# Two transformer blocks mixing attention, convolution, pooling and gated feed-forward layers

A Trainium2 kernel in Tile, and a series of changes to it. Each change is traced through the code, then its result is given.

The host packs every weight matrix into units of up to sixteen 128 by 128 blocks, and `emit_all` walks the units in four ticks each. `prefetch` loads a unit by DMA, `split_hi` on ScalarE and `split_lo` on VectorE turn each half of it into a float32r high part and its remainder, and TensorE accumulates the products in the four `acc` PSUM tiles. Work that follows a finished accumulator is filed by tick in `posts` and `extras`, and generators in `running` advance one step per tick. The residual `X`, the split activations `A` and the shared `mix` and `stg` buffers stay in SBUF. Dependency tracking on the tiles orders writers and readers across engines, and the buffer counts of the pools decide when a slot is taken again.

## The inputs

The reference program's inputs, by name, type and shape:

~~~text
x: float32 [1, 256, 2048]
mem: float32 [1, 256, 2048]
g_mix: float32 [1, 2048]
g_mem: float32 [1, 2048]
w_in: float32 [1, 2048, 3584]
conv_w: float32 [1, 3, 768]
pool_w: float32 [1, 4, 192, 192]
pool_scale: float32 [1, 768]
w_kv: float32 [1, 2048, 1024]
w_out: float32 [1, 2048, 2048]
g_ffn: float32 [1, 2048]
w_up: float32 [1, 2048, 11264]
ffn_conv_w: float32 [1, 3, 11264]
ffn_conv_b: float32 [1, 11264]
w_down: float32 [1, 5632, 2048]
g_final: float32 [2048]
norm_attn_2: float32 [1, 2048]
w_in_2: float32 [1, 2048, 6144]
lambda_qk_2: float32 [1, 4, 64]
subln_2: float32 [1, 128]
w_out_2: float32 [1, 2048, 2048]
norm_ffn_2: float32 [1, 2048]
w_gate_2: float32 [1, 2048, 5632]
w_up_2: float32 [1, 2048, 5632]
w_down_2: float32 [1, 5632, 2048]
norm_final_2: float32 [2048]
~~~

## The kernel

This version passes the check below.

~~~python
import math
from contextlib import ExitStack
import numpy as np
import concourse.bass as bass
import concourse.tile as tile
from concourse import mybir
from concourse._compat import with_exitstack
F32 = mybir.dt.float32
F32R = mybir.dt.float32r
I32 = mybir.dt.int32
AF = mybir.ActivationFunctionType
ALU = mybir.AluOpType
AX = mybir.AxisListType
PSUM = bass.MemoryType.PSUM
P = 128
D = 2048
S = 256
KT = D // P
DC = 768
DFF = 5632
FT = DFF // P
PARTS = ((0, 16), (16, 30), (30, 44))
UB = 16
EPS = 1e-6
SUBLN_EPS = 1e-5
WINDOWS = (2, 4, 8, 16)
PAD = 16
POOL_PAIRS = ((0, (0, 1)), (1, (0, 1, 2)), (2, (1, 2)), (3, (3, 4)), (4, (3, 4, 5)), (5, (4, 5)))
GAINS = ("g_mix", "g_mem", "g_ffn", "g_final", "norm_attn_2", "norm_ffn_2", "norm_final_2")
C_CONVW = 16 * len(GAINS)
C_PSCALE = C_CONVW + 18
C_FCW = C_PSCALE + 6
C_FCB = C_FCW + 3 * 2 * FT
C_SUBLN = C_FCB + 2 * FT
NCOL = C_SUBLN + 1
K_IDENT = 0
K_INVK = K_IDENT + P
K_PTBL = K_INVK + 6
K_COSA = K_PTBL + 6 * PAD
K_SINA = K_COSA + S
K_COSB = K_SINA + S
K_SINB = K_COSB + S
K_BIAS = K_SINB + S
NK = K_BIAS + 2 * S
def _rope_table(rot):
    inv = np.float32(500000.0) ** (-np.arange(0, rot, 2, dtype=np.float32) / np.float32(rot))
    ang = inv.astype(np.float32)[:, None] * np.arange(S, dtype=np.float32)[None, :]
    return np.cos(ang), np.sin(ang)
def late_order(ms, ks, late=2):
    ms, ks = list(ms), list(ks)
    if not late:
        return [(m, k) for m in ms for k in ks]
    both = [(m, k) for part in (ks[:-late], ks[-late:]) for m in ms[:2] for k in part]
    return both + [(m, k) for m in ms[2:] for k in ks]
def constants():
    k = np.zeros((P, NK), np.float32)
    k[:, K_IDENT:K_IDENT + P] = np.eye(P, dtype=np.float32)
    for j in range(6):
        for p in range(P):
            w = WINDOWS[(j * P + p) // 192]
            k[p, K_INVK + j] = 1.0 / w
            k[p, K_PTBL + j * PAD:K_PTBL + (j + 1) * PAD] = 1.0 / np.minimum(np.arange(PAD) + 1.0, w)
    c, s = _rope_table(32)
    k[:, K_COSA:K_COSA + S] = 1.0
    k[0:16, K_COSA:K_COSA + S] = c
    k[16:32, K_COSA:K_COSA + S] = c
    k[0:16, K_SINA:K_SINA + S] = -s
    k[16:32, K_SINA:K_SINA + S] = s
    c, s = _rope_table(16)
    k[:, K_COSB:K_COSB + S] = 1.0
    for b in (0, 64):
        k[b:b + 8, K_COSB:K_COSB + S] = c
        k[b + 8:b + 16, K_COSB:K_COSB + S] = c
        k[b:b + 8, K_SINB:K_SINB + S] = -s
        k[b + 8:b + 16, K_SINB:K_SINB + S] = s
    i = np.arange(S)
    d = np.abs(i[:, None] - i[None, :])
    n = (d <= 64).astype(np.float64) + (d % 4 == 0) + (d % 16 == 0)
    bias = np.where(n > 0, np.log(np.maximum(n, 1.0)), -1e30).astype(np.float32)
    k[:, K_BIAS:] = bias.reshape(2, P, S).transpose(1, 0, 2).reshape(P, 2 * S)
    return k
@with_exitstack
def tile_two_blocks(ctx: ExitStack, tc: tile.TileContext, a: dict, out: bass.AP):
    nc = tc.nc
    pool = lambda name, bufs, **kw: ctx.enter_context(tc.tile_pool(name=name, bufs=bufs, **kw))
    cst = pool("cst", 1)
    wraw_p = pool("wraw", 3)
    whi_p = pool("whi", 4)
    wlo_p = pool("wlo", 4)
    big = pool("big", 1)
    t1 = pool("t1", 14)
    qk_p = pool("qk", 6)
    t2 = pool("t2", 4)
    pl_p = pool("pl", 1)
    sm = pool("sm", 4)
    acc_p = pool("acc", 4, space=PSUM)
    s_p = pool("s_ps", 2, space=PSUM)
    m_p = pool("m_ps", 2, space=PSUM)
    kc = cst.tile([P, NK], F32, name="kc")
    vec = cst.tile([P, NCOL], F32, name="vec")
    ones = cst.tile([P, P], F32, name="ones")
    ident = kc[:, K_IDENT:K_IDENT + P]
    X = big.tile([P, KT, S], F32, name="X")
    A = big.tile([P, KT, 2 * S], F32R, name="A")
    def gain(name, kt):
        c = GAINS.index(name) * KT + kt
        return vec[:, c:c + 1]
    def col(c):
        return vec[:, c:c + 1]
    units = []
    posts = {}
    extras = {}
    running = []
    def post(t, fn):
        posts.setdefault(t, []).append(fn)
    def extra(t, fn):
        extras.setdefault(t, []).append(fn)
    def stage(t):
        for g in running[:]:
            if next(g, running) is running:
                running.remove(g)
        for fn in posts.pop(t, ()):
            g = fn()
            if g is not None and next(g, running) is not running:
                running.append(g)
    raws = {}
    halves = {}
    HB = UB * P // 2
    def prefetch(i):
        if i < len(units) and i not in raws:
            src, width, _ = units[i]
            raw = wraw_p.tile([P, UB * P], F32, tag="raw", name=f"raw{i}")
            pieces = 4 if i == 0 else 1
            n = width // pieces
            for q in range(pieces):
                nc.sync.dma_start(raw[:, q * n:(q + 1) * n], src[:, q * n:(q + 1) * n])
            raws[i] = raw
    def split_hi(j):
        i, second = divmod(j, 2)
        c0 = HB * second
        if i >= len(units) or c0 >= units[i][1]:
            return
        n = min(units[i][1] - c0, HB)
        hi = whi_p.tile([P, HB], F32R, tag="hi", name=f"hi{j}")
        nc.scalar.activation(hi[:, :n], raws[i][:, c0:c0 + n], AF.Copy)
        halves[j] = (hi, None)
    def split_lo(j):
        i, second = divmod(j, 2)
        c0 = HB * second
        if i >= len(units) or c0 >= units[i][1]:
            return
        n = min(units[i][1] - c0, HB)
        hi = halves[j][0]
        lo = wlo_p.tile([P, HB], F32R, tag="lo", name=f"lo{j}")
        nc.vector.tensor_tensor(out=lo[:, :n], in0=raws[i][:, c0:c0 + n], in1=hi[:, :n].bitcast(F32), op=ALU.subtract)
        halves[j] = (hi, lo)
    def weights(i, c0, c1):
        j = 2 * i + c0 // HB
        hi, lo = halves[j]
        c = slice(c0 % HB, (c1 - 1) % HB + 1)
        return hi[:, c], lo[:, c]
    def add_unit(src, width, emit):
        units.append((src, width, emit))
        return len(units) - 1
    def ws_units(src, blocks, done, ready=0):
        accs = {}
        for u in range(0, len(blocks), UB):
            part = blocks[u:u + UB]
            def emit(i, q, part=part):
                for b, (m, mov, st, sp) in list(enumerate(part))[4 * q:4 * q + 4]:
                    if st:
                        accs[m] = acc_p.tile([P, 2 * S], F32, tag="acc", name="acc")
                    hi, lo = weights(i, b * P, (b + 1) * P)
                    a, x = accs[m], mov()
                    if not sp:
                        nc.tensor.matmul(a, lhsT=hi, rhs=x, start=st, stop=False)
                    nc.tensor.matmul(a[:, S:], lhsT=lo, rhs=x[:, :S], start=False, stop=False)
                    if sp:
                        nc.tensor.matmul(a, lhsT=hi, rhs=x, start=st, stop=True)
            i = add_unit(src[u // UB], len(part) * P, emit)
            for b, (m, _, _, sp) in enumerate(part):
                if sp:
                    post(max(4 * i + b // 4 + 1, ready), lambda m=m: done(m, accs.pop(m)))
    act_movs = [lambda kt=kt: A[:, kt, :] for kt in range(KT)]
    def full_blocks(ms, movs, late=2):
        n = len(movs)
        return [(m, movs[k], k == 0, k == n - 1) for m, k in late_order(ms, range(n), late)]
    def vs_units(src, act, done, ready=0):
        accs = []
        for g in range(KT // 4):
            def emit(i, b, g=g):
                if g == 0 and b == 0:
                    for _ in range(2):
                        ac = acc_p.tile([P, 512], F32, tag="acc", name="acc")
                        accs.append(ac)
                kt = 4 * g + b
                x = act()[:, kt, :]
                hi, lo = weights(i, b * 512, (b + 1) * 512)
                for t in range(2):
                    xh, xl = x[:, t * P:(t + 1) * P], x[:, S + t * P:S + (t + 1) * P]
                    nc.tensor.matmul(accs[t], lhsT=xh, rhs=hi, start=kt == 0, stop=False)
                    nc.tensor.matmul(accs[t], lhsT=xh, rhs=lo, start=False, stop=False)
                    nc.tensor.matmul(accs[t], lhsT=xl, rhs=hi, start=False, stop=kt == KT - 1)
            i = add_unit(src[g], UB * P, emit)
        for t in range(2):
            post(max(4 * i + 4, ready) + t, lambda t=t: done(t, accs[t]))
    def rsqrt_small(src, n, scale, eps):
        v = sm.tile([P, n], F32, tag=f"rs_v{n}", name="rs_v")
        ib = sm.tile([P, n], I32, tag=f"rs_i{n}", name="rs_i")
        y = sm.tile([P, n], F32, tag=f"rs_y{n}", name="rs_y")
        t = sm.tile([P, n], F32, tag=f"rs_t{n}", name="rs_t")
        nc.vector.tensor_scalar(out=v, in0=src, scalar1=scale, scalar2=eps, op0=ALU.mult, op1=ALU.add)
        nc.vector.tensor_scalar(out=ib, in0=v.bitcast(I32), scalar1=1, scalar2=None, op0=ALU.logical_shift_right)
        nc.vector.tensor_scalar(out=y.bitcast(I32), in0=ib, scalar1=-1.0, scalar2=float(0x5F3759DF),
                                op0=ALU.mult, op1=ALU.add)
        for _ in range(3):
            nc.vector.tensor_tensor(out=t, in0=y, in1=y, op=ALU.mult)
            nc.vector.scalar_tensor_tensor(out=t, in0=t, scalar=-0.5, in1=v, op0=ALU.mult, op1=ALU.mult)
            nc.vector.scalar_tensor_tensor(out=y, in0=t, scalar=1.5, in1=y, op0=ALU.add, op1=ALU.mult)
        return y
    class Norm:
        def __init__(self, name, n=KT):
            self.sq = big.tile([P, S], F32, tag="sq", name=f"sq_{name}", bufs=1)
            self.R = big.tile([P, S], F32, tag="R", name=f"R_{name}", bufs=2)
            self.n, self.of = 0, n
        def add(self, x):
            self.n += 1
            if self.n == 1:
                nc.scalar.activation(self.sq, x, AF.Square)
                return
            q = t1.tile([P, S], F32, tag="t", name="sqt")
            nc.scalar.activation(q, x, AF.Square)
            if self.n < self.of:
                nc.gpsimd.tensor_tensor(out=self.sq, in0=self.sq, in1=q, op=ALU.add)
            else:
                self.last = q
        def columns(self, dst):
            for t in range(2):
                x = slice(t * P, (t + 1) * P)
                nc.tensor.matmul(dst[:, t:t + 1], lhsT=self.sq[:, x], rhs=ones[:, 0:1], start=True, stop=False)
                nc.tensor.matmul(dst[:, t:t + 1], lhsT=self.last[:, x], rhs=ones[:, 0:1], start=False, stop=True)
        def sums(self):
            self.ps = m_p.tile([P, 512], F32, tag="m", name="nps")
            self.columns(self.ps)
        def solve(self):
            self.r = rsqrt_small(self.ps[:, 0:2], 2, 1.0 / D, EPS)
            self.dg = t1.tile([P, 2, P], F32, tag="t", name="dg")
            for t in range(2):
                nc.vector.tensor_scalar(out=self.dg[:, t, :], in0=ident, scalar1=self.r[:, t:t + 1], scalar2=None,
                                        op0=ALU.mult)
        def spread(self):
            self.ps2 = m_p.tile([P, 512], F32, tag="m", name="nps2")
            nc.tensor.matmul(self.ps2[:, :S], lhsT=ones, rhs=self.dg.rearrange("p a b -> p (a b)"),
                             start=True, stop=True)
        def keep(self):
            nc.scalar.activation(self.R, self.ps2[:, :S], AF.Copy)
        def at(self, t):
            extra(t + 2, self.sums)
            post(t + 3, self.solve)
            extra(t + 7, self.spread)
            post(t + 8, self.keep)
            return t + 8
    class TwoNorms(Norm):
        def __init__(self, name):
            super().__init__(name)
            self.inner = Norm.__new__(Norm)
            self.inner.sq = big.tile([P, S], F32, tag="sq2", name=f"sq2_{name}", bufs=1)
            self.inner.n, self.inner.of = 0, KT
            self.R1 = self.inner.sq
        def sums(self):
            self.ps = m_p.tile([P, 512], F32, tag="m", name="nps")
            self.columns(self.ps)
            self.inner.columns(self.ps[:, 2:])
        def solve(self):
            r1 = rsqrt_small(self.ps[:, 2:4], 2, 1.0 / D, EPS)
            ms = sm.tile([P, 2], F32, tag="ms", name="ms")
            nc.vector.tensor_tensor(out=ms, in0=self.ps[:, 0:2], in1=r1, op=ALU.mult)
            nc.vector.tensor_tensor(out=ms, in0=ms, in1=r1, op=ALU.mult)
            r2 = rsqrt_small(ms, 2, 1.0 / D, EPS)
            self.r = sm.tile([P, 2], F32, tag="r12", name="r12", bufs=1)
            nc.vector.tensor_tensor(out=self.r, in0=r1, in1=r2, op=ALU.mult)
            self.dg = t2.tile([P, 2, 2, P], F32, tag="t2", name="dg2")
            for n, r in enumerate((self.r, r1)):
                for t in range(2):
                    nc.vector.tensor_scalar(out=self.dg[:, n, t, :], in0=ident, scalar1=r[:, t:t + 1], scalar2=None,
                                            op0=ALU.mult)
        def spread(self):
            self.ps2 = m_p.tile([P, 512], F32, tag="m", name="nps2")
            nc.tensor.matmul(self.ps2, lhsT=ones, rhs=self.dg.rearrange("p n a b -> p (n a b)"), start=True, stop=True)
        def keep(self):
            nc.scalar.activation(self.R, self.ps2[:, :S], AF.Copy)
            nc.scalar.activation(self.R1, self.ps2[:, S:], AF.Copy)
    def put_act(kt, g, x, a):
        hi = a[:, kt, :S]
        nc.vector.tensor_scalar(out=hi, in0=x, scalar1=g, scalar2=None, op0=ALU.mult)
        nc.vector.scalar_tensor_tensor(out=a[:, kt, S:], in0=x, scalar=g, in1=hi.bitcast(F32),
                                       op0=ALU.mult, op1=ALU.subtract)
    def put_pair(hl, src, scale=None):
        h = hl[:, :S]
        if scale is None:
            nc.scalar.activation(h, src, AF.Copy)
            yield
            nc.vector.tensor_tensor(out=hl[:, S:], in0=src, in1=h.bitcast(F32), op=ALU.subtract)
        else:
            nc.scalar.activation(h, src, AF.Copy, scale=scale)
            yield
            nc.vector.scalar_tensor_tensor(out=hl[:, S:], in0=src, scalar=scale, in1=h.bitcast(F32),
                                           op0=ALU.mult, op1=ALU.subtract)
    def whole(acc, dst=None):
        z = t1.tile([P, S], F32, tag="t", name="z")
        nc.scalar.activation(z, acc[:, S:], AF.Copy)
        yield
        nc.vector.tensor_tensor(out=z if dst is None else dst, in0=acc[:, :S], in1=z, op=ALU.add)
        return z if dst is None else dst
    def scaled(acc, R, dst=None):
        z = yield from whole(acc)
        d = z if dst is None else dst
        nc.vector.tensor_tensor(out=d, in0=z, in1=R, op=ALU.mult)
        return d
    def scores(q, k, parts=(slice(0, P),)):
        ps = [s_p.tile([P, 2, S], F32, tag="s", name="s_ps") for _ in parts]
        for t in range(2):
            for c, pp in enumerate(parts):
                nc.tensor.matmul(ps[c][:, t, :], lhsT=q[pp, t * P:(t + 1) * P], rhs=k[pp, :], start=True, stop=True)
        return ps
    def softmax(src, scale, normalise=True):
        mx = sm.tile([P, 2], F32, tag="mx", name="mx")
        nc.vector.tensor_reduce(out=mx, in_=src, op=ALU.max, axis=AX.X, negate=True)
        if scale != 1.0:
            nc.vector.tensor_scalar(out=mx, in0=mx, scalar1=scale, scalar2=None, op0=ALU.mult)
        yield
        p = t2.tile([P, 2, S], F32, tag="t2", name="probs")
        su = sm.tile([P, 2], F32, tag="su", name="su")
        for t in range(2):
            nc.scalar.activation(p[:, t, :], src[:, t, :], AF.Exp, bias=mx[:, t:t + 1], scale=scale,
                                 accum_out=su[:, t:t + 1])
        yield
        rs = sm.tile([P, 2], F32, tag="rsu", name="rsu")
        nc.vector.reciprocal(out=rs, in_=su)
        if normalise:
            for t in range(2):
                nc.scalar.activation(p[:, t, :], p[:, t, :], AF.Copy, scale=rs[:, t:t + 1])
        return p, rs
    def head_times(t0, s0, s1, s2, s3, s4, s5):
        extra(t0, s0)
        post(t0 + 2, s1)
        extra(t0 + 6, s2)
        post(t0 + 8, s3)
        extra(t0 + 9, s4)
        post(t0 + 11, s5)
    def transposed(p):
        ps = m_p.tile([P, 2, S], F32, tag="m", name="pT_ps")
        for j in range(2):
            for t in range(2):
                nc.tensor.transpose(ps[:, j, t * P:(t + 1) * P], p[:, t, j * P:(j + 1) * P], ident)
        return ps
    def kept_t(ps):
        pt = t2.tile([P, 2, S], F32, tag="t2", name="pT")
        nc.scalar.activation(pt, ps, AF.Copy)
        return pt
    gm = cst.tile([P, KT], F32, name="gm")
    stg = big.tile([P, KT, S], F32, tag="stg", name="memT")
    M = big.tile([P, KT, 2 * S], F32R, tag="mix", name="M")
    mem_v = a["memT"].rearrange("(k p) t -> p k t", p=P)
    x_v = a["xT"].rearrange("(k p) t -> p k t", p=P)
    lam_in = t2.tile([P, 4, 64], F32, tag="t2", name="lam_in")
    def first_unit():
        raw = wraw_p.tile([P, UB * P], F32, tag="raw", name="raw0")
        raws[0] = raw
        nc.sync.dma_start(gm, a["gm"])
        n = 4 * P
        for q in range(4):
            nc.sync.dma_start(raw[:, q * n:(q + 1) * n], units[0][0][:, q * n:(q + 1) * n])
            nc.sync.dma_start(stg[:, q, :], mem_v[:, q, :])
        prefetch(1)
        nc.sync.dma_start(stg[:, 4:10, :], mem_v[:, 4:10, :])
        prefetch(2)
        nc.sync.dma_start(stg[:, 10:, :], mem_v[:, 10:, :])
        nc.sync.dma_start(vec, a["vec"])
        nc.sync.dma_start(kc, a["kc"])
        for j in range(2):
            hi = whi_p.tile([P, HB], F32R, tag="hi", name=f"hi{j}")
            lo = wlo_p.tile([P, HB], F32R, tag="lo", name=f"lo{j}")
            for q in range(2):
                c = slice(q * n, (q + 1) * n)
                r = raw[:, j * HB + q * n:j * HB + (q + 1) * n]
                nc.scalar.activation(hi[:, c], r, AF.Copy)
                mem_act(2 * j + q)
                nc.vector.tensor_tensor(out=lo[:, c], in0=r, in1=hi[:, c].bitcast(F32), op=ALU.subtract)
            halves[j] = (hi, lo)
        split_hi(2)
    def later_loads():
        for q in range(2):
            nc.sync.dma_start(X[:, 8 * q:8 * q + 8, :], x_v[:, 8 * q:8 * q + 8, :])
        nc.sync.dma_start(lam_in.rearrange("p a b -> p (a b)"), a["lam"].partition_broadcast(P))
    lam = cst.tile([P, 1], F32, name="lam")
    slg = cst.tile([P, 1], F32, name="slg")
    def lambdas():
        pr = t2.tile([P, 2, 64], F32, tag="t2", name="lam_pr")
        li = lam_in.rearrange("p (a b) d -> p a b d", b=2)
        nc.vector.tensor_tensor(out=pr, in0=li[:, :, 0, :], in1=li[:, :, 1, :], op=ALU.mult)
        sl = sm.tile([P, 2], F32, tag="lam_s", name="lam_s", bufs=1)
        nc.vector.tensor_reduce(out=sl, in_=pr, op=ALU.add, axis=AX.X)
        nc.scalar.activation(sl, sl, AF.Exp)
        lam0 = 0.8 - 0.6 * math.exp(-0.3 * 0)
        nc.vector.scalar_tensor_tensor(out=lam, in0=sl[:, 0:1], scalar=lam0, in1=sl[:, 1:2],
                                       op0=ALU.add, op1=ALU.subtract)
        nc.vector.tensor_scalar(out=slg, in0=col(C_SUBLN), scalar1=1.0 - lam0, scalar2=None, op0=ALU.mult)
    n_mem = Norm("mem")
    n_x = Norm("x")
    kqv = {}
    def mem_act(kt):
        put_act(kt, gm[:, kt:kt + 1], stg[:, kt, :], M)
    def mem_sq(kt):
        n_mem.add(stg[:, kt, :])
    def x_act(kt):
        put_act(kt, gain("g_mix", kt), X[:, kt, :], A)
        n_x.add(X[:, kt, :])
    def new_kqv():
        kqv["t"] = big.tile([P, 12 * S], F32, tag="stg", name="kqv")
    def k_sb(h):
        return kqv["t"][:, h * S:(h + 1) * S]
    def v_sb(t):
        return kqv["t"][:, (4 + 2 * t) * S:(6 + 2 * t) * S]
    def q_sb(h):
        return kqv["t"][:, (8 + h) * S:(9 + h) * S]
    for kt in range(4, KT):
        post(kt - 4, lambda kt=kt: mem_act(kt))
    for kt in range(KT):
        post(kt // 2, lambda kt=kt: mem_sq(kt))
    r_mem = n_mem.at(7)
    post(r_mem, new_kqv)
    mem_mov = [lambda kt=kt: M[:, kt, :] for kt in range(KT)]
    def mem_v_done(t, acc):
        nc.scalar.activation(v_sb(t), acc, AF.Copy, scale=n_mem.r[:, t:t + 1])
    vs_units(a["w_v"], lambda: M, mem_v_done, ready=r_mem)
    ws_units(a["w_k"], full_blocks(range(4), mem_mov), lambda h, acc: scaled(acc, n_mem.R, k_sb(h)), ready=r_mem)
    post(1, later_loads)
    for kt in range(KT):
        post(14 + kt, lambda kt=kt: x_act(kt))
    post(18, lambdas)
    r_x = n_x.at(29)
    mix = {}
    def new_mix():
        mix["t"] = big.tile([P, KT, 2 * S], F32R, tag="mix", name="mix")
    u_q = len(units)
    assert u_q == 8
    post(4 * u_q, new_mix)
    ws_units(a["w_in"], full_blocks(range(4), act_movs), lambda h, acc: scaled(acc, n_x.R, q_sb(h)), ready=r_x)
    att_scale = 1.0 / math.sqrt(P)
    def xatt_head(h, t0):
        st = {}
        def s0():
            st["s"] = scores(q_sb(h), k_sb(h))[0]
        def s1():
            st["p"], _ = yield from softmax(st["s"], att_scale)
        def s2():
            st["tp"] = transposed(st["p"])
        def s3():
            st["pt"] = kept_t(st["tp"])
        def s4():
            o = m_p.tile([P, 512], F32, tag="m", name="o_ps")
            for j in range(2):
                nc.tensor.matmul(o[:, :S], lhsT=v_sb(j)[:, h * P:(h + 1) * P], rhs=st["pt"][:, j, :],
                                 start=j == 0, stop=j == 1)
            st["o"] = o
        def s5():
            yield from put_pair(mix["t"][:, 12 + h, :], st["o"][:, :S])
        head_times(t0, s0, s1, s2, s3, s4, s5)
    for h in range(4):
        xatt_head(h, 4 * u_q + 12 + 9 * h)
    pooled_hl = {}
    pads = [pl_p.tile([P, PAD + S], F32, name=f"pad{j}") for j in range(3)]
    def clear_pads():
        for t in pads:
            nc.gpsimd.memset(t[:, :PAD], 0.0)
    post(4, clear_pads)
    def pooled(j, acc):
        v, s, o = pads
        lo_w = WINDOWS[(j * P) // 192]
        hi_w = WINDOWS[(j * P + P - 1) // 192]
        yield from scaled(acc, n_x.R, v[:, PAD:])
        yield
        cur, nxt = v, s
        w = 1
        while w < hi_w:
            nc.vector.tensor_tensor(out=nxt[:, PAD:], in0=cur[:, PAD:], in1=cur[:, PAD - w:PAD + S - w], op=ALU.add)
            if lo_w <= w:
                nc.vector.tensor_copy(nxt[0:64, PAD:], cur[0:64, PAD:])
            prev = cur
            cur = nxt
            nxt = o if prev is v else prev
            w *= 2
            if w == 4:
                yield
        sm_t = cur
        yield
        pf = t1.tile([P, S], F32, tag="t", name="pf")
        nc.vector.scalar_tensor_tensor(out=pf, in0=sm_t[:, PAD:], scalar=kc[:, K_INVK + j:K_INVK + j + 1],
                                       in1=v[:, PAD:], op0=ALU.mult, op1=ALU.subtract)
        nc.vector.tensor_tensor(out=pf[:, :PAD], in0=sm_t[:, PAD:2 * PAD],
                                in1=kc[:, K_PTBL + j * PAD:K_PTBL + (j + 1) * PAD], op=ALU.mult)
        nc.vector.tensor_tensor(out=pf[:, :PAD], in0=pf[:, :PAD], in1=v[:, PAD:2 * PAD], op=ALU.subtract)
        pooled_hl[j] = qk_p.tile([P, 2 * S], F32R, tag="qk", name=f"poolHL{j}")
        yield from put_pair(pooled_hl[j], pf)
    ws_units(a["w_in"][4:], full_blocks(range(6), act_movs, 0), pooled, ready=r_x)
    conv = {}
    def conv_z(m, acc):
        i, what = divmod(m, 3)
        z = yield from scaled(acc, n_x.R)
        conv[what] = z
        if what == 1:
            u = conv[0]
            nc.vector.tensor_tensor(out=u, in0=conv[0], in1=z, op=ALU.mult)
            conv["c"] = yield from causal(u, [col(C_CONVW + 3 * i + j) for j in range(3)], None)
        elif what == 2:
            o = t1.tile([P, S], F32, tag="t", name="co")
            nc.vector.tensor_tensor(out=o, in0=conv["c"], in1=z, op=ALU.mult)
            yield from put_pair(mix["t"][:, i, :], o)
    def causal(z, w, b):
        c = t1.tile([P, S], F32, tag="t", name="c")
        if b is None:
            nc.scalar.activation(c, z, AF.Copy, scale=w[2])
        else:
            nc.scalar.activation(c, z, AF.Identity, scale=w[2], bias=b)
        yield
        for s in (1, 2):
            nc.vector.scalar_tensor_tensor(out=c[:, s:], in0=z[:, :S - s], scalar=w[2 - s], in1=c[:, s:],
                                           op0=ALU.mult, op1=ALU.add)
        return c
    ws_units(a["w_in"][10:], full_blocks(range(12), act_movs), conv_z, ready=r_x)
    pool_blocks = []
    for j, ins in POOL_PAIRS:
        for i in ins:
            pool_blocks.append((j, (lambda i=i: pooled_hl[i]), i == ins[0], i == ins[-1]))
    def pool_out(j, acc):
        z = yield from whole(acc)
        yield from put_pair(mix["t"][:, 6 + j, :], z, scale=col(C_PSCALE + j))
    ws_units(a["pool_w"], pool_blocks, pool_out)
    ws_units(a["w_in"][22:], full_blocks(range(12, 18), act_movs), conv_z, ready=r_x)
    def residual(gname, norm, scaled_to=None):
        def add(dst, m, acc):
            nc.vector.tensor_tensor(out=dst, in0=acc[:, :S], in1=X[:, m, :], op=ALU.add)
            nc.vector.tensor_tensor(out=dst, in0=acc[:, S:], in1=dst, op=ALU.add)
        def twice(m, acc):
            x = t1.tile([P, S], F32, tag="t", name="xr")
            add(x, m, acc)
            nc.vector.tensor_scalar(out=X[:, m, :], in0=x, scalar1=gain("g_final", m), scalar2=None, op0=ALU.mult)
            put_act(m, gain(gname, m), X[:, m, :], A)
            norm.inner.add(x)
            norm.add(X[:, m, :])
        def done(m, acc):
            x = X[:, m, :]
            add(x, m, acc)
            if gname is not None:
                put_act(m, gain(gname, m), x, A)
            if norm is not None:
                norm.add(x)
            if scaled_to is not None:
                nc.vector.tensor_scalar(out=scaled_to()[:, m, :], in0=x, scalar1=gain("norm_final_2", m), scalar2=None,
                                        op0=ALU.mult)
        return twice if isinstance(norm, TwoNorms) else done
    mix_mov = [lambda kt=kt: mix["t"][:, kt, :] for kt in [12, 13, 14, 15] + list(range(6, 12)) + list(range(6))]
    n_f = Norm("ffn")
    ws_units(a["w_out"], full_blocks(range(KT), mix_mov), residual("g_ffn", n_f))
    r_f = n_f.at(4 * len(units))
    hid = {}
    def feed_forward(up, down, gate_val, ready, following):
        u0 = d0 = 0
        for part, (f0, f1) in enumerate(PARTS):
            nt = f1 - f0
            def new_hid():
                hid["t"] = big.tile([P, KT, 2 * S], F32R, tag="mix", name="hid")
            post(max(4 * len(units) + 2, ready), new_hid)
            ws_units(up[u0:], full_blocks(range(2 * f0, 2 * f1), act_movs),
                     lambda m, acc, f0=f0: gate_val(m, acc, f0), ready=ready)
            u0 += 2 * nt
            movs = [lambda k=k: hid["t"][:, k, :] for k in range(nt)]
            last = part == len(PARTS) - 1
            ws_units(down[d0:], full_blocks(range(KT), movs), following if last else residual(None, None))
            d0 += nt
    gv = {}
    def conv_gate(m, acc, f0):
        f, is_val = divmod(m, 2)
        ch = f + FT * is_val
        z = yield from scaled(acc, n_f.R)
        c = yield from causal(z, [col(C_FCW + 3 * ch + j) for j in range(3)], col(C_FCB + ch))
        yield from glu(c, is_val, f - f0)
    def glu(c, is_val, k):
        if not is_val:
            s = t1.tile([P, S], F32, tag="t", name="silu")
            nc.scalar.activation(s, c, AF.Silu)
            gv[k] = s
        else:
            yield
            o = t1.tile([P, S], F32, tag="t", name="hid")
            nc.vector.tensor_tensor(out=o, in0=gv.pop(k), in1=c, op=ALU.mult)
            yield from put_pair(hid["t"][:, k, :], o)
    n_a = TwoNorms("attn")
    feed_forward(a["w_up"], a["w_down"], conv_gate, r_f, residual("norm_attn_2", n_a))
    r_a = n_a.at(4 * len(units))
    vv = {}
    def new_vv():
        vv["t"] = big.tile([P, 2, D], F32, tag="stg", name="vv")
        mix["t"] = big.tile([P, KT, 2 * S], F32R, tag="mix", name="y")
        for c in (K_COSA, K_COSB, K_SINA, K_SINB):
            nc.vector.tensor_tensor(out=kc[:, c:c + S], in0=kc[:, c:c + S], in1=n_a.R, op=ALU.mult)
    def scale_x(kt):
        nc.vector.tensor_tensor(out=X[:, kt, :], in0=X[:, kt, :], in1=n_a.R1, op=ALU.mult)
    post(r_a, new_vv)
    for kt in range(KT):
        post(r_a + 2 + kt, lambda kt=kt: scale_x(kt))
    def keep_v(base):
        def done(t, acc):
            nc.scalar.activation(vv["t"][:, t, base:base + 512], acc, AF.Copy, scale=n_a.r[:, t:t + 1])
        return done
    qk = {}
    def rope(kind):
        np_ = 32 if kind == "a" else P
        cc, ss = (K_COSA, K_SINA) if kind == "a" else (K_COSB, K_SINB)
        half = 16 if kind == "a" else 8
        mask = list(range(32))
        for i in range(half):
            mask[i], mask[i + half] = i + half, i
        def done(m, acc):
            u = yield from whole(acc)
            h, is_k = divmod(m, 2)
            if not is_k:
                qk[kind, h] = qk_p.tile([P, 2, S], F32, tag="qk", name="qk")
            z = qk[kind, h][:, is_k, :]
            w = t1.tile([P, S], F32, tag="t", name="rw")
            nc.vector.stream_shuffle(w[:np_, :], u[:np_, :], mask=mask)
            nc.vector.tensor_tensor(out=z, in0=u, in1=kc[:, cc:cc + S], op=ALU.mult)
            yield
            nc.vector.tensor_tensor(out=w[:np_, :], in0=w[:np_, :], in1=kc[:np_, ss:ss + S], op=ALU.mult)
            nc.vector.tensor_tensor(out=z[:np_, :], in0=z[:np_, :], in1=w[:np_, :], op=ALU.add)
        return done
    def head_a(h, t0):
        st = {}
        def s0():
            st["s"] = scores(qk["a", h][:, 0, :], qk["a", h][:, 1, :])[0]
        def s1():
            b = t2.tile([P, 2, S], F32, tag="t2", name="sb")
            nc.vector.scalar_tensor_tensor(out=b.rearrange("p a b -> p (a b)"), in0=st["s"].rearrange("p a b -> p (a b)"),
                                           scalar=P ** -0.5, in1=kc[:, K_BIAS:], op0=ALU.mult, op1=ALU.add)
            st["p"], _ = yield from softmax(b, 1.0)
        def s2():
            st["tp"] = transposed(st["p"])
        def s3():
            st["pt"] = kept_t(st["tp"])
        def s4():
            o = m_p.tile([P, 512], F32, tag="m", name="o_ps")
            for j in range(2):
                nc.tensor.matmul(o[:, :S], lhsT=vv["t"][:, j, h * P:(h + 1) * P], rhs=st["pt"][:, j, :],
                                 start=j == 0, stop=j == 1)
            st["o"] = o
        def s5():
            yield from put_pair(mix["t"][:, h, :], st["o"][:, :S])
        head_times(t0, s0, s1, s2, s3, s4, s5)
    def head_b(h, t0):
        st = {}
        def s0():
            st["s"] = scores(qk["b", h][:, 0, :], qk["b", h][:, 1, :], (slice(0, 64), slice(64, P)))
        def s1():
            first, second = softmax(st["s"][0], 0.125, False), softmax(st["s"][1], 0.125, False)
            for _ in range(2):
                next(first)
                next(second)
                yield
            (p0, r0), (p1, r1) = [value_of(g) for g in (first, second)]
            rl = sm.tile([P, 2], F32, tag="rl", name="rl")
            nc.vector.tensor_scalar(out=rl, in0=r1, scalar1=lam[:, 0:1], scalar2=None, op0=ALU.mult)
            for t in range(2):
                nc.scalar.activation(p1[:, t, :], p1[:, t, :], AF.Copy, scale=rl[:, t:t + 1])
            yield
            for t in range(2):
                nc.vector.scalar_tensor_tensor(out=p0[:, t, :], in0=p0[:, t, :], scalar=r0[:, t:t + 1],
                                               in1=p1[:, t, :], op0=ALU.mult, op1=ALU.subtract)
            st["p"] = p0
        def s2():
            st["tp"] = transposed(st["p"])
        def s3():
            st["pt"] = kept_t(st["tp"])
        def s4():
            o = m_p.tile([P, 2, P], F32, tag="m", name="o_ps")
            for t in range(2):
                for j in range(2):
                    nc.tensor.matmul(o[:, t, :], lhsT=st["pt"][:, j, t * P:(t + 1) * P],
                                     rhs=vv["t"][:, j, (8 + h) * P:(9 + h) * P], start=j == 0, stop=j == 1)
            st["o"] = o
        def s5():
            y = t1.tile([P, 2, P], F32, tag="t", name="y")
            sq = t1.tile([P, 2, P], F32, tag="t", name="ysq")
            su = sm.tile([P, 2], F32, tag="ysu", name="ysu")
            for t in range(2):
                nc.scalar.activation(sq[:, t, :], st["o"][:, t, :], AF.Square, accum_out=su[:, t:t + 1])
            yield
            r = rsqrt_small(su, 2, 1.0 / P, SUBLN_EPS)
            for t in range(2):
                nc.scalar.activation(y[:, t, :], st["o"][:, t, :], AF.Copy, scale=r[:, t:t + 1])
            st["y"] = y
        def s6():
            yt = m_p.tile([P, 512], F32, tag="m", name="yT_ps")
            for t in range(2):
                nc.tensor.transpose(yt[:, t * P:(t + 1) * P], st["y"][:, t, :], ident)
            st["yt"] = yt
        def s7():
            yield from put_pair(mix["t"][:, 8 + h, :], st["yt"][:, :S], scale=slg)
        head_times(t0, s0, s1, s2, s3, s4, s5)
        extra(t0 + 14, s6)
        post(t0 + 16, s7)
    def value_of(g):
        try:
            next(g)
        except StopIteration as e:
            return e.value
    for c in range(2):
        vs_units(a["w_vb"][4 * c:], lambda: A, keep_v(1024 + 512 * c), ready=r_a)
    t0 = 4 * len(units) + 11
    for h in range(8):
        head_b(h, t0 + 11 * h)
    ws_units(a["w_qkb"], full_blocks(range(16), act_movs), rope("b"))
    for c in range(2):
        vs_units(a["w_va"][4 * c:], lambda: A, keep_v(512 * c))
    t0 = 4 * len(units) + 11
    for h in range(8):
        head_a(h, t0 + 9 * h)
    ws_units(a["w_qka"], full_blocks(range(16), act_movs), rope("a"))
    n_g = Norm("ffn2")
    y_mov = [lambda kt=kt: mix["t"][:, kt, :] for kt in range(KT)]
    ws_units(a["w_out_2"], full_blocks(range(KT), y_mov[8:]), residual(None, None))
    ws_units(a["w_out_2"][8:], full_blocks(range(KT), y_mov[:8]), residual("norm_ffn_2", n_g))
    r_g = n_g.at(4 * len(units))
    def gate_up(m, acc, f0):
        f, is_val = divmod(m, 2)
        z = yield from scaled(acc, n_g.R)
        yield from glu(z, is_val, f - f0)
    n_e = Norm("end")
    end = {}
    def new_end():
        end["t"] = big.tile([P, KT, S], F32, tag="stg", name="end")
    post(4 * len(units), new_end)
    feed_forward(a["w_gu_2"], a["w_down_2"], gate_up, r_g, residual(None, n_e, lambda: end["t"]))
    out_v = out.rearrange("(k p) t -> p k t", p=P)
    def finish():
        n_e.sums()
        n_e.solve()
        n_e.spread()
        n_e.keep()
        o = end["t"]
        for engine, k0, k1, R in ((nc.vector, 0, 2, n_e.ps2[:, :S]), (nc.gpsimd, 12, 14, n_e.R), (nc.vector, 2, 5, n_e.R),
                                  (nc.vector, 5, 8, n_e.R), (nc.gpsimd, 14, 16, n_e.R), (nc.vector, 8, 10, n_e.R),
                                  (nc.vector, 10, 12, n_e.R)):
            x = o[:, k0:k1, :]
            engine.tensor_tensor(out=x, in0=x, in1=R.unsqueeze(1).to_broadcast([P, k1 - k0, S]), op=ALU.mult)
            nc.sync.dma_start(out_v[:, k0:k1, :], x)
    def emit_all():
        nc.vector.memset(ones, 1.0)
        first_unit()
        n = len(units)
        for t in range(4 * n):
            i, q = divmod(t, 4)
            if q == 0:
                prefetch(i + 3)
            if q == 2:
                split_hi(2 * i + 4)
            stage(t)
            if q == 0:
                split_lo(2 * i + 2)
                split_hi(2 * i + 3)
            elif q == 1:
                split_lo(2 * i + 3)
            units[i][2](i, q)
            for fn in extras.pop(t, ()):
                fn()
        t = 4 * n
        while posts or extras or running:
            stage(t)
            for fn in extras.pop(t, ()):
                fn()
            t += 1
        finish()
    with tc.manual_schedule():
        emit_all()
def _blocks(w, order):
    k, n = w.shape
    b = w.reshape(k // P, P, n // P, P)
    rows = np.array([r for r, _ in order])
    cols = np.array([c for _, c in order])
    got = b[rows, :, cols, :]
    per = min(UB, len(order))
    return np.ascontiguousarray(got.reshape(-1, per, P, P).transpose(0, 2, 1, 3)).reshape(-1, P, per * P)
def _moving(w):
    n = w.shape[1] // 512
    return np.ascontiguousarray(w.reshape(4, 4, P, n, 512).transpose(3, 0, 2, 1, 4)).reshape(-1, P, 4 * 512)
def _cols(w, cols, rows=None, late=2):
    rows = range(w.shape[0] // P) if rows is None else rows
    return _blocks(w, [(r, c) for c, r in late_order(cols, rows, late)])
def _layout(i):
    f = {k: np.asarray(v) for k, v in i.items()}
    a = {}
    vec = [f[n].reshape(KT, P).T for n in GAINS]
    vec.append(f["conv_w"][0].reshape(3, 6, P).transpose(2, 1, 0).reshape(P, 18))
    vec.append(f["pool_scale"][0].reshape(6, P).T)
    vec.append(f["ffn_conv_w"][0].reshape(3, 2 * FT, P).transpose(2, 1, 0).reshape(P, 6 * FT))
    vec.append(f["ffn_conv_b"][0].reshape(2 * FT, P).T)
    vec.append(f["subln_2"].reshape(1, P).T)
    a["vec"] = np.ascontiguousarray(np.concatenate(vec, axis=1))
    a["kc"] = constants()
    a["lam"] = np.ascontiguousarray(f["lambda_qk_2"].reshape(256))
    a["xT"] = np.ascontiguousarray(f["x"][0].T)
    a["memT"] = np.ascontiguousarray(f["mem"][0].T)
    w_kv = f["w_kv"][0]
    a["w_k"] = _cols(w_kv, range(4))
    a["w_v"] = _moving(w_kv[:, 512:])
    a["gm"] = np.ascontiguousarray(f["g_mem"].reshape(KT, P).T)
    conv = [c + 6 * t for c in range(6) for t in (1, 2, 0)]
    a["w_in"] = np.concatenate([_cols(f["w_in"][0], c, late=late) for c, late in (
        (range(24, 28), 2), (range(18, 24), 0), (conv[:12], 2), (conv[12:], 2))])
    pw = np.zeros((DC, DC), np.float32)
    for g in range(4):
        pw[192 * g:192 * g + 192, 192 * g:192 * g + 192] = f["pool_w"][0, g]
    a["pool_w"] = _blocks(pw, [(i, j) for j, ins in POOL_PAIRS for i in ins])
    a["w_out"] = _cols(f["w_out"][0], range(KT), [12, 13, 14, 15] + list(range(6, 12)) + list(range(6)))
    def up(w):
        return np.concatenate([_cols(w, [c for t in range(f0, f1) for c in (t, FT + t)]) for f0, f1 in PARTS])
    def down(w):
        return np.concatenate([_cols(w, range(KT), range(f0, f1)) for f0, f1 in PARTS])
    a["w_up"] = up(f["w_up"][0])
    a["w_down"] = down(f["w_down"][0])
    w2 = f["w_in_2"][0]
    a["w_va"] = _moving(w2[:, 2048:3072])
    a["w_qka"] = _cols(w2, [c for h in range(8) for c in (h, 8 + h)])
    a["w_vb"] = _moving(w2[:, 5120:])
    a["w_qkb"] = _cols(w2, [c for h in range(8) for c in (24 + h, 32 + h)])
    a["w_out_2"] = np.concatenate([_cols(f["w_out_2"][0], range(KT), r) for r in (range(8, 16), range(8))])
    a["w_gu_2"] = up(np.concatenate([f["w_gate_2"][0], f["w_up_2"][0]], axis=1))
    a["w_down_2"] = down(f["w_down_2"][0])
    return a
def kernel(**inputs):
    import concourse.bacc as _bacc
    from concourse.bass_utils import run_bass_kernel_spmd as _run
    arrays = _layout(inputs)
    nc = _bacc.Bacc("TRN2", target_bir_lowering=False, num_devices=1)
    aps = {k: nc.dram_tensor(f"in_{k}", v.shape, mybir.dt.from_np(v.dtype), kind="ExternalInput").ap()
           for k, v in arrays.items()}
    out = nc.dram_tensor("out_0", (D, S), F32, kind="ExternalOutput").ap()
    with tile.TileContext(nc) as tc:
        tile_two_blocks(tc, aps, out)
    r = _run(nc, [{f"in_{k}": v for k, v in arrays.items()}], core_ids=[0])
    return np.ascontiguousarray(r.results[0]["out_0"].T)[None]
~~~

## The check

Each version is built for the chip and then run in the instruction-level simulator with its race detector on. The run must end, and the outputs must be finite and agree with the reference within bounds. A version can fail by a data race (a PSUM bank conflict among them), a semaphore race, a deadlock, NaN or inf, wrong values, a read of memory that it has not written, or a refusal by the build. The simulator fills memory that was never written with NaN and refuses most reads of bytes that still belong to an earlier tile. Tile gives a tile its slot at its first write; tiles of one tag take their slots in the order in which the code first writes them, while other ready work may be reordered; a deadlock over slots is found when the kernel is built.

## Change 1, to the kernel above

~~~diff
--- before.py
+++ after.py
@@ -48,8 +48,6 @@
     return np.cos(ang), np.sin(ang)
 def late_order(ms, ks, late=2):
     ms, ks = list(ms), list(ks)
-    if not late:
-        return [(m, k) for m in ms for k in ks]
     both = [(m, k) for part in (ks[:-late], ks[-late:]) for m in ms[:2] for k in part]
     return both + [(m, k) for m in ms[2:] for k in ks]
 def constants():
@@ -89,7 +87,7 @@
     wlo_p = pool("wlo", 4)
     big = pool("big", 1)
     t1 = pool("t1", 14)
-    qk_p = pool("qk", 6)
+    qk_p = pool("qk", 12)
     t2 = pool("t2", 4)
     pl_p = pool("pl", 1)
     sm = pool("sm", 4)
@@ -767,10 +765,13 @@
             stage(t)
             if q == 0:
                 split_lo(2 * i + 2)
+            elif q == 1:
                 split_hi(2 * i + 3)
-            elif q == 1:
+            elif q == 2:
                 split_lo(2 * i + 3)
             units[i][2](i, q)
+            if q == 3:
+                split_hi(2 * i + 4)
             for fn in extras.pop(t, ()):
                 fn()
         t = 4 * n
@@ -793,9 +794,9 @@
 def _moving(w):
     n = w.shape[1] // 512
     return np.ascontiguousarray(w.reshape(4, 4, P, n, 512).transpose(3, 0, 2, 1, 4)).reshape(-1, P, 4 * 512)
-def _cols(w, cols, rows=None, late=2):
+def _cols(w, cols, rows=None):
     rows = range(w.shape[0] // P) if rows is None else rows
-    return _blocks(w, [(r, c) for c, r in late_order(cols, rows, late)])
+    return _blocks(w, [(r, c) for c, r in late_order(cols, rows)])
 def _layout(i):
     f = {k: np.asarray(v) for k, v in i.items()}
     a = {}
@@ -815,8 +816,7 @@
     a["w_v"] = _moving(w_kv[:, 512:])
     a["gm"] = np.ascontiguousarray(f["g_mem"].reshape(KT, P).T)
     conv = [c + 6 * t for c in range(6) for t in (1, 2, 0)]
-    a["w_in"] = np.concatenate([_cols(f["w_in"][0], c, late=late) for c, late in (
-        (range(24, 28), 2), (range(18, 24), 0), (conv[:12], 2), (conv[12:], 2))])
+    a["w_in"] = np.concatenate([_cols(f["w_in"][0], c) for c in (range(24, 28), range(18, 24), conv[:12], conv[12:])])
     pw = np.zeros((DC, DC), np.float32)
     for g in range(4):
         pw[192 * g:192 * g + 192, 192 * g:192 * g + 192] = f["pool_w"][0, g]
~~~

The change drops the late-zero branch of `late_order` and the `late` argument of `_cols`, raises `qk_p` to 12 buffers, moves `split_hi(2 * i + 3)` and `split_lo(2 * i + 3)` one tick later, and calls `split_hi(2 * i + 4)` at tick 3 as well as at tick 2. Two things are to be checked: whether the pools still fit in a partition of SBUF with the larger `qk_p`, and whether `a["w_in"]` holds its pooled-column blocks in the order `full_blocks(range(6), act_movs, 0)` consumes them.

A tile of tag `qk` is `[P, 2 * S]` or `[P, 2, S]` of 4-byte elements, 2 KiB per partition, so 12 buffers take 24 KiB. The pools opened before `t2` ask for about 9.5 KiB in `cst` (`kc` is 1766 words, `vec` 489), 24 in `wraw_p`, 16 each in `whi_p` and `wlo_p`, 100 in `big` (`X` 16, `A` 32, `mix` 32, `stg` 16, the norm tiles 4), 14 in `t1` and 24 in `qk_p`. That is about 203.5 KiB. The Trainium skill's page "SBUF — State Buffer" gives 224 less 16 of descriptor scratch, 208 KiB. `t2` needs four slots of 2 KiB, and under 5 KiB remain, so the pool cannot be placed.

`_cols` now packs `range(18, 24)` with `late=2`, while `full_blocks(range(6), act_movs, 0)` still walks column by column, because `ks[:-0]` is empty and `ks[-0:]` is everything. Blocks 14 to 29 would meet the wrong `(m, k)`. This second fault shows only in computed values, and the pools are placed before anything computes. The doubled `split_hi` spends a third `hi` slot in each unit, a matter of slots inside pools that already have a place.

Verdict: the build refuses it.

Result: the version was refused by the build.

~~~text
ValueError: Not enough space for pool "t2" with 8 kb per partition, max_allocated=0 in MemoryType.SB. There was 4.375 kb per partition left
  Pool allocated at kernel.py:83
  line 849, in kernel: tile_two_blocks(tc, aps, out)
~~~

## Change 2, to the kernel above

~~~diff
--- before.py
+++ after.py
@@ -257,9 +257,9 @@
         def at(self, t):
             extra(t + 2, self.sums)
             post(t + 3, self.solve)
-            extra(t + 7, self.spread)
-            post(t + 8, self.keep)
-            return t + 8
+            extra(t + 5, self.spread)
+            post(t + 6, self.keep)
+            return t + 6
     class TwoNorms(Norm):
         def __init__(self, name):
             super().__init__(name)
@@ -538,7 +538,7 @@
         yield from put_pair(mix["t"][:, 6 + j, :], z, scale=col(C_PSCALE + j))
     ws_units(a["pool_w"], pool_blocks, pool_out)
     ws_units(a["w_in"][22:], full_blocks(range(12, 18), act_movs), conv_z, ready=r_x)
-    def residual(gname, norm, scaled_to=None):
+    def residual(gname, norm):
         def add(dst, m, acc):
             nc.vector.tensor_tensor(out=dst, in0=acc[:, :S], in1=X[:, m, :], op=ALU.add)
             nc.vector.tensor_tensor(out=dst, in0=acc[:, S:], in1=dst, op=ALU.add)
@@ -556,16 +556,13 @@
                 put_act(m, gain(gname, m), x, A)
             if norm is not None:
                 norm.add(x)
-            if scaled_to is not None:
-                nc.vector.tensor_scalar(out=scaled_to()[:, m, :], in0=x, scalar1=gain("norm_final_2", m), scalar2=None,
-                                        op0=ALU.mult)
         return twice if isinstance(norm, TwoNorms) else done
     mix_mov = [lambda kt=kt: mix["t"][:, kt, :] for kt in [12, 13, 14, 15] + list(range(6, 12)) + list(range(6))]
     n_f = Norm("ffn")
     ws_units(a["w_out"], full_blocks(range(KT), mix_mov), residual("g_ffn", n_f))
     r_f = n_f.at(4 * len(units))
     hid = {}
-    def feed_forward(up, down, gate_val, ready, following):
+    def feed_forward(up, down, gate_val, next_gain, norm, ready):
         u0 = d0 = 0
         for part, (f0, f1) in enumerate(PARTS):
             nt = f1 - f0
@@ -577,7 +574,7 @@
             u0 += 2 * nt
             movs = [lambda k=k: hid["t"][:, k, :] for k in range(nt)]
             last = part == len(PARTS) - 1
-            ws_units(down[d0:], full_blocks(range(KT), movs), following if last else residual(None, None))
+            ws_units(down[d0:], full_blocks(range(KT), movs), residual(next_gain if last else None, norm if last else None))
             d0 += nt
     gv = {}
     def conv_gate(m, acc, f0):
@@ -597,7 +594,7 @@
             nc.vector.tensor_tensor(out=o, in0=gv.pop(k), in1=c, op=ALU.mult)
             yield from put_pair(hid["t"][:, k, :], o)
     n_a = TwoNorms("attn")
-    feed_forward(a["w_up"], a["w_down"], conv_gate, r_f, residual("norm_attn_2", n_a))
+    feed_forward(a["w_up"], a["w_down"], conv_gate, "norm_attn_2", n_a, r_f)
     r_a = n_a.at(4 * len(units))
     vv = {}
     def new_vv():
@@ -736,24 +733,20 @@
         z = yield from scaled(acc, n_g.R)
         yield from glu(z, is_val, f - f0)
     n_e = Norm("end")
-    end = {}
-    def new_end():
-        end["t"] = big.tile([P, KT, S], F32, tag="stg", name="end")
-    post(4 * len(units), new_end)
-    feed_forward(a["w_gu_2"], a["w_down_2"], gate_up, r_g, residual(None, n_e, lambda: end["t"]))
+    feed_forward(a["w_gu_2"], a["w_down_2"], gate_up, None, n_e, r_g)
     out_v = out.rearrange("(k p) t -> p k t", p=P)
     def finish():
         n_e.sums()
         n_e.solve()
         n_e.spread()
         n_e.keep()
-        o = end["t"]
-        for engine, k0, k1, R in ((nc.vector, 0, 2, n_e.ps2[:, :S]), (nc.gpsimd, 12, 14, n_e.R), (nc.vector, 2, 5, n_e.R),
-                                  (nc.vector, 5, 8, n_e.R), (nc.gpsimd, 14, 16, n_e.R), (nc.vector, 8, 10, n_e.R),
-                                  (nc.vector, 10, 12, n_e.R)):
-            x = o[:, k0:k1, :]
-            engine.tensor_tensor(out=x, in0=x, in1=R.unsqueeze(1).to_broadcast([P, k1 - k0, S]), op=ALU.mult)
-            nc.sync.dma_start(out_v[:, k0:k1, :], x)
+        for q in range(8):
+            o = t2.tile([P, 2, S], F32, tag="t2", name="o")
+            for k in range(2):
+                kt = 2 * q + k
+                nc.vector.scalar_tensor_tensor(out=o[:, k, :], in0=X[:, kt, :], scalar=gain("norm_final_2", kt),
+                                               in1=n_e.R, op0=ALU.mult, op1=ALU.mult)
+            nc.sync.dma_start(out_v[:, 2 * q:2 * q + 2, :], o)
     def emit_all():
         nc.vector.memset(ones, 1.0)
         first_unit()
@@ -762,15 +755,16 @@
             i, q = divmod(t, 4)
             if q == 0:
                 prefetch(i + 3)
-            if q == 2:
-                split_hi(2 * i + 4)
             stage(t)
             if q == 0:
                 split_lo(2 * i + 2)
+            elif q == 1:
                 split_hi(2 * i + 3)
-            elif q == 1:
+            elif q == 2:
                 split_lo(2 * i + 3)
             units[i][2](i, q)
+            if q == 3:
+                split_hi(2 * i + 4)
             for fn in extras.pop(t, ()):
                 fn()
         t = 4 * n
~~~

The change moves `spread` and `keep` two ticks earlier, reschedules the weight splits, and has `finish` compute the output from `X` through `t2` tiles instead of `end["t"]`. Two things are to be checked: whether each `hi` and `lo` half is written before `weights` hands it to a matmul, and whether `keep` writes `R` before any consumer released at `t + 6` reads it.

`first_unit` writes halves 0 and 1 and calls `split_hi(2)`. After that, half 2i gets its `hi` at tick 3 of unit i-2 and its `lo` at tick 0 of unit i-1; half 2i+1 gets them at ticks 1 and 2 of unit i-1. `weights` reads them from tick 0 of unit i, so all four exist. Half j+4 takes the slot of half j. A half is 8 blocks and a tick consumes 4, so half 2i is last read at tick 1, before `split_hi(2 * i + 4)` at tick 3; half 2i+1 is last read at tick 3, before tick 1 of unit i+1.

`solve` runs at t+3, `spread` after the matmuls of t+5, `keep` at t+6. Consumers need the value `at` returns, so `keep` enters the list for t+6 ahead of them and `stage` runs that list in order. `new_vv` follows it there, and `scaled` reads `R` one tick after it starts.

`finish` runs once `posts` is empty, calls `n_e.keep()` before its loop, and forms `X` times gain times `R`.

Verdict: it passes the check.

Result: the version passed the check.

## Change 3, to the kernel above

~~~diff
--- before.py
+++ after.py
@@ -556,9 +556,6 @@
                 put_act(m, gain(gname, m), x, A)
             if norm is not None:
                 norm.add(x)
-            if scaled_to is not None:
-                nc.vector.tensor_scalar(out=scaled_to()[:, m, :], in0=x, scalar1=gain("norm_final_2", m), scalar2=None,
-                                        op0=ALU.mult)
         return twice if isinstance(norm, TwoNorms) else done
     mix_mov = [lambda kt=kt: mix["t"][:, kt, :] for kt in [12, 13, 14, 15] + list(range(6, 12)) + list(range(6))]
     n_f = Norm("ffn")
~~~

The change removes from `done` in `residual` the `tensor_scalar` that writes `scaled_to()`, leaving the parameter, `new_end` and `finish` as they are. Two things are to be checked: whether every slice of `end["t"]` is written before `finish` multiplies it in place, and whether the `norm_final_2` gain is applied once to each output row.

`new_end` only creates `end["t"]`, tag `stg`, in a pool with one buffer. The tag was earlier held by `memT`, `kqv` and `vv`. `vv` is `[P, 2, D]` and `end` is `[P, KT, S]`, both 4096 fp32 words or 16 KiB, so they cover the same bytes. The deleted `tensor_scalar` was the write that filled slice `m` of `end` as each column finished.

Without it, the first instruction on `end` is in `finish`: `engine.tensor_tensor(out=x, in0=x, in1=R.unsqueeze(1)...)` with `x = o[:, k0:k1, :]`, `k0` 0 and `k1` 2. It takes its operand from the tile it is about to write for the first time. The 512 words it reads were last written by `keep_v(0)` as `vv["t"][:, 0, 0:512]`, so the read meets bytes that still belong to `vv` and is refused. A chip would multiply those value rows by `R` and store them.

The gain is a second fault: `finish` multiplies by `R` alone, and `gain("norm_final_2", m)` stood in the deleted line. The illegal read comes before any output can be compared.

Verdict: it reads memory that it has not written, or goes out of bounds.

Result: the version read memory that it had not written, or went out of bounds.

~~~text
RuntimeError: Attempt to read data for sbuf tensor end_13948 (id: 2038) accessed memory that's potentially conflicting with
  - vv_10167 (line 601, id: 1447)
~~~

## Change 4, on top of change 2

~~~diff
--- before.py
+++ after.py
@@ -503,7 +503,7 @@
         nc.vector.tensor_tensor(out=pf[:, :PAD], in0=pf[:, :PAD], in1=v[:, PAD:2 * PAD], op=ALU.subtract)
         pooled_hl[j] = qk_p.tile([P, 2 * S], F32R, tag="qk", name=f"poolHL{j}")
         yield from put_pair(pooled_hl[j], pf)
-    ws_units(a["w_in"][4:], full_blocks(range(6), act_movs, 0), pooled, ready=r_x)
+    ws_units(a["w_in"][4:], full_blocks(range(6), act_movs), pooled, ready=r_x)
     conv = {}
     def conv_z(m, acc):
         i, what = divmod(m, 3)
~~~

The change lets the pooled `w_in` units use the default `late=2` block order instead of `late=0`. Two things are to be checked: whether the blocks that `_layout` packs for `range(18, 24)` follow the order the kernel now consumes, and whether each `pooled` generator finishes with the shared `pads` before another writes them.

`_layout` packs `range(18, 24)` with `late` 0, so position n holds column n // 16 and row n % 16. The kernel now consumes by `late_order(range(6), range(16), 2)`: positions 0 to 13 are m=0, 14 to 27 are m=1 with k 0 to 13, 28 and 29 are m=0 with k 14 and 15, 30 and 31 are m=1 again. Position 14 therefore holds the weights of column 0, row 14, and `emit` multiplies them with `A[:, 0, :]` into the accumulator of m=1. Sixteen blocks, 14 to 29, meet the wrong operand, so both accumulators hold wrong sums with every flag legal.

The pads are a second fault. These units are 12 to 17; m=0 stops in unit 13 at b=13 and m=1 at b=15, and both post at tick 56. At 57 the first generator writes `pads[0]` and the second overwrites it; at 58 the first reads the other's values. The sums are already wrong before `pooled` starts, so the packing is met first. The pooled channels enter `mix`, then `X`, and spoil the output.

Verdict: it gives wrong values.

Result: the version gave wrong values.

~~~text
output 0 (1, 256, 2048): relative error 5.436e-01 (under 2e-2 is asked for); farthest at (0, 244, 661): -3.724177837371826 for 6.374314785003662
~~~

## Change 5, to the kernel above

This one passes the check and is taken as given; a later change starts from it.

~~~diff
--- before.py
+++ after.py
@@ -48,8 +48,6 @@
     return np.cos(ang), np.sin(ang)
 def late_order(ms, ks, late=2):
     ms, ks = list(ms), list(ks)
-    if not late:
-        return [(m, k) for m in ms for k in ks]
     both = [(m, k) for part in (ks[:-late], ks[-late:]) for m in ms[:2] for k in part]
     return both + [(m, k) for m in ms[2:] for k in ks]
 def constants():
~~~

## Change 6, on top of change 5

~~~diff
--- before.py
+++ after.py
@@ -87,7 +87,7 @@
     wlo_p = pool("wlo", 4)
     big = pool("big", 1)
     t1 = pool("t1", 14)
-    qk_p = pool("qk", 6)
+    qk_p = pool("qk", 12)
     t2 = pool("t2", 4)
     pl_p = pool("pl", 1)
     sm = pool("sm", 4)
~~~

The change raises the buffer count of `qk_p` from 6 to 12. Two things are to be checked: whether all the SBUF pools together still fit in the usable bytes of a partition, and whether the `poolHL` and `qk` tiles that share the tag `qk` each keep their slot until their last matmul has read them.

Both kinds of tile under tag `qk` are 512 four-byte words, 2 KiB per partition, so `qk_p` grows from 12 to 24 KiB. In opening order the pools take about 9.5 KiB for `cst`, 24 for `wraw_p` (3 of 8), 16 for `whi_p` and 16 for `wlo_p` (4 of 4 each), 100 for `big`, 14 for `t1` and now 24 for `qk_p`. In `big`, `A` and `mix` are 32 each, `X` and `stg` 16 each, and `sq`, `sq2` and two `R` make 4. The sum is about 203.5 KiB. The Trainium skill's page "SBUF — State Buffer" leaves 208 KiB usable on trn2. `t2` comes next with 4 buffers of 2 KiB, 8 KiB in all, and less than 5 are free. The pool has no place, and `pl_p` and `sm` would still follow it.

As to the slots, six `poolHL` and sixteen `qk` tiles share the tag. A count of 12 makes a slot come round after 12 tiles where 6 did before, and with either count a tile's release depends on all its accessors, so no reader loses its tile. The kernel stops at the placement of `t2`, before any tile is written.

Verdict: the build refuses it.

Result: the version was refused by the build.

~~~text
ValueError: Not enough space for pool "t2" with 8 kb per partition, max_allocated=0 in MemoryType.SB. There was 4.375 kb per partition left
  Pool allocated at kernel.py:83
  line 847, in kernel: tile_two_blocks(tc, aps, out)
~~~

## Change 7, on top of change 2

~~~diff
--- before.py
+++ after.py
@@ -257,9 +257,9 @@
         def at(self, t):
             extra(t + 2, self.sums)
             post(t + 3, self.solve)
-            extra(t + 5, self.spread)
-            post(t + 6, self.keep)
-            return t + 6
+            extra(t + 7, self.spread)
+            post(t + 8, self.keep)
+            return t + 8
     class TwoNorms(Norm):
         def __init__(self, name):
             super().__init__(name)
~~~

The change moves `spread` to `t + 7` and `keep` to `t + 8` in `Norm.at`, and returns `t + 8` as the ready tick. Two things are to be checked: whether the accumulators held until the later ready tick are released before `acc_p` needs a fifth slot, and whether `keep` writes `R` and `R1` before `scaled`, `new_vv` and `scale_x` read them.

Let T be the tick passed as `4 * len(units)`. The next `ws_units` opens m=0 at T and m=1 at T+3; with `late=2` their last blocks are 29 and 31, so both post at `max(T + 8, ready)`, which is T+8. The later ready tick holds nothing back. At T+8 and T+9 `whole` reads both accumulators; m=2 opens at T+8, m=3 at T+12, and the fifth, m=4, at T+16. The `vs_units` after `r_a` post at T+16 and T+17, past T+8. For the first norms, ready is 15 and 37, while the first posts fall at 16 and 40. So a slot is free whenever one is needed.

`spread` is issued after the matmuls of T+7 and `keep` runs in `stage(T + 8)`. It was posted inside `at`, before any consumer, and the list runs in order. `new_vv` stands behind it in that list and multiplies the tables by `n_a.R`. `scaled` reads `R` at T+9, after the yield in `whole`. `scale_x` reads `R1` from T+10. Each read is traced after its write, so the dependency tracking orders them.

Verdict: it passes the check.

Result: the version passed the check.
